# A change to a kernel

A Trainium2 kernel in raw Bass. Each change is traced through the code before it is run; then its result is given, and at the end why.

## The inputs

From the reference program:

~~~python
D_MODEL = 1024
BATCH = 1
SEQ = 256
DEPTH = 2
GRID_W = 64
NA_HEADS = 8
NA_HEAD_DIM = 64
NA_WIDTH = NA_HEADS * NA_HEAD_DIM
NA_WIN_R = 8
NA_WIN_C = 16
DA_HEADS = 4
DA_HEAD_DIM = 64
DA_V_DIM = 2 * DA_HEAD_DIM
DA_WIDTH = DA_HEADS * DA_V_DIM
MIX_WIDTH = NA_WIDTH + DA_WIDTH
IN_COLS = 4 * NA_WIDTH + 4 * DA_WIDTH
Q_BLOCK = 128
T5_BUCKETS = 32
T5_MAX_EXACT = 8
T5_MAX_DIST = 128
NORM_EPS = 1e-6
SUBLN_EPS = 1e-5
N_MEM = 256
N_MIXERS = 3
HEAD_DIM = 64
MIX_HEADS = 12
MIX_WIDTH_2 = MIX_HEADS * HEAD_DIM
XA_HEADS = 4
XA_WIDTH = XA_HEADS * HEAD_DIM
OUT_IN = MIX_WIDTH_2 + XA_WIDTH
ROPE_THETA = 500000.0
ROT_DIM = HEAD_DIM // 4
LN_EPS = 1e-5
RMS_EPS = 1e-6
DEEPNORM_ALPHA = (2.0 * DEPTH) ** 0.25
DEEPNORM_BETA = (8.0 * DEPTH) ** -0.25
NSA_KV_HEADS = 4
NSA_GROUP = MIX_HEADS // NSA_KV_HEADS
NSA_KV_WIDTH = NSA_KV_HEADS * HEAD_DIM
CMP_LEN = 32
CMP_STRIDE = 16
CMP_HIDDEN = 128
SEL_BLOCK = 64
SEL_TOPK = 16
WINDOW = 512
NSA_QBLOCK = 32
MLA_Q_RANK = 256
MLA_V = 64
def setup_inputs(seed=0):
    out = dict(first_inputs(seed))
    for name, value in second_inputs(seed + 1).items():
        if name != "x":
            out[name + "_2"] = value
    return out
def setup_inputs(seed=0):
    import zlib
    import numpy as np
    out = dict(_drawn_inputs(seed))
    spreads = {}
    factors = {'norm_g': 3.612,
     'na_rpb': 4.175,
     'subln_g': 8.0,
     'final_g': 4.54,
     'nsa_cmp_pe_2': 5.167,
     'mla_q_norm_2': 8.0,
     'mla_kv_norm_2': 8.0,
     'moe_b_grp_2': 7.693,
     'moe_b_exp_2': 6.194}
    for name, (base, spread) in spreads.items():
        noise = np.random.default_rng([zlib.crc32(name.encode()), seed]).standard_normal(out[name].shape)
        drawn = base * np.exp(spread * noise) if base else spread * noise
        out[name] = __import__('jax').numpy.asarray(drawn.astype(out[name].dtype))
    for name, factor in factors.items():
        out[name] = (out[name] * factor).astype(out[name].dtype)
    return out
~~~

## The kernel

This version passes the check below. Parts that the changes do not touch are left out, as marked.

~~~python
import math
from contextlib import ExitStack
import concourse.bass as bass
# ... lines 4 to 9 stand in the diff
AX = mybir.AxisListType
P = 128
S = 256
D = 1024
NC = D // P
NEG = -1.0e30
LOW = -3.0e38
# ... lines 17 to 22 stand in the diff
NBLK = -(-S // CAP)
def I(fn, *args, **kw):
    return lambda: fn(*args, **kw)
class Queue:
    def __init__(self, sem):
        self.sem = sem
# ... lines 29 to 31 left out
    def wait(self, *toks):
        for tok in toks:
            for sem, value in tok:
                if self.known.get(id(sem), 0) < value:
                    self.known[id(sem)] = value
                    self.todo.append(lambda e, sem=sem, value=value: e.wait_ge(sem, value))
    def run(self, fn, *toks):
        self.wait(*toks)
        self.n += 1
        sem = self.sem
        self.todo.append(lambda e: fn().then_inc(sem, 1))
        return [(sem, self.n)]
    def quiet(self, fn, *toks):
        self.wait(*toks)
        self.todo.append(lambda e: fn())
    def dma(self, dst, src, sem, *toks):
        self.wait(*toks)
        self.todo.append(lambda e: e.dma_start(dst, src).then_inc(sem, 16))
    def flag(self, ap, most, *toks):
        box = []
        self.wait(*toks)
        self.todo.append(lambda e: box.append(e.value_load(ap, min_val=0, max_val=most)))
# ... lines 54 to 57 left out
    def end(self, limit):
        if self.n:
            self.wait([(self.sem, self.n)])
# ... lines 61 to 63 left out
        def branch(e):
            with e.If(box[0] > limit):
                for fn in body:
                    fn(e)
        self.todo.append(branch)
        if self.n:
            self.wait([(self.sem, self.n)])
        self.n += 1
        sem = self.sem
        self.todo.append(lambda e: e.sem_inc(sem, 1))
        return [(sem, self.n)]
    def emit(self, eng):
        for fn in self.todo:
            fn(eng)
class Buf:
    def __init__(self, mem):
        self.ap = mem[tuple(slice(None) for _ in mem.shape)]
        self.free = []
# ... lines 82 to 85 left out
    def get(self):
        b = self.bufs[self.i % len(self.bufs)]
        self.i += 1
        return b
def build_program(nc, T, out):
    with ExitStack() as ctx:
        def sb(name, shape, dt=F32):
            return ctx.enter_context(nc.sbuf_tensor(name, shape, dt))
        def sem(name):
            return ctx.enter_context(nc.semaphore(name))
# ... lines 96 to 107 stand in the diff
        mkT = sb("mkT", [P, 2, 2, S])
        mv = sb("mv", [P, 2, 2, S])
        gb = sb("gb", [P, 2, D])
        small = sb("small", [P, 1024])
        st = sb("st", [P, 1536])
        ident = sb("ident", [P, P])
        caus = sb("caus", [P, S])
# ... lines 115 to 121 stand in the diff
            cols[0] += n
            assert cols[0] <= 1536
            return st[:, cols[0] - n:cols[0]]
        scol = [0]
        def keep(n):
            scol[0] += n
            assert scol[0] <= 1024, scol
            return small[:, scol[0] - n:scol[0]]
        nload = [0]
        def load(pairs, *toks, q=None):
            s = sem(f"s_l{nload[0]}")
            nload[0] += 1
            for dst, src in pairs:
# ... lines 135 to 146 stand in the diff
                w_unit(src, c0, n, k * i, k)
        def by_cols(src, c0, n):
            for i in range(0, n, 256):
                w_unit(src, c0 + i, min(256, n - i))
        def kv_unit(h2):
            def f(slot):
                v = slot[:, :].rearrange("p (c k j d) -> p c k j d", c=NC, k=2, j=2)
# ... lines 154 to 165 stand in the diff
                by_rows(T["w_in"][l], 2048 * a + 1024, 512)
# ... lines 167 to 176 stand in the diff
                kv_unit(0)
                kv_unit(1)
                by_rows(w, 1280, 512)
# ... lines 180 to 195 stand in the diff
                    by_cols(T["moe_w_up_2"][l, e], 0, 512)
                if e:
# ... lines 198 to 220 stand in the diff
                fn = I(nc.tensor.matmul, out_ap, l, r, start=(i == 0), stop=(i == len(pairs) - 1))
                if i == len(pairs) - 1:
                    return pe.run(fn)
                pe.quiet(fn)
        def flip(out_ap, in_ap):
            k = in_ap.shape[0]
            return I(nc.tensor.transpose, out_ap, in_ap, ident[0:k, 0:k])
        turn = [0]
        def evac(out_ap, in_ap, *toks, scale=None, eng=None):
            turn[0] += 1
            if eng is None:
                eng = act if turn[0] % 2 else dve
            if eng is act:
                return act.run(I(nc.scalar.activation, out_ap, in_ap, ACT.Copy, scale=1.0 if scale is None else scale), *toks)
            if scale is None:
                return dve.run(I(nc.vector.tensor_copy, out_ap, in_ap), *toks)
            return dve.run(I(nc.vector.tensor_scalar, out_ap, in_ap, scale, None, ALU.mult), *toks)
        def flip_all(src, dst, nch, *toks, gain=None):
            got = []
            for c2 in range(0, nch, 2):
                n = min(2, nch - c2)
                b = ringT.get()
                pe.wait(b.free, *toks)
                for i in range(n):
                    for t in range(2):
                        fn = flip(b.ap[:, (i * 2 + t) * P:(i * 2 + t + 1) * P], src[:, t, (c2 + i) * P:(c2 + i + 1) * P])
                        if i == n - 1 and t == 1:
                            tok = pe.run(fn)
                        else:
                            pe.quiet(fn)
                if gain is None:
                    b.free = evac(dst[:, c2:c2 + n, :], b.ap[:, 0:n * S].rearrange("p (c s) -> p c s", c=n), tok)
                else:
                    for i in range(n):
                        b.free = dve.run(I(nc.vector.tensor_scalar,
# ... lines 256 to 261 stand in the diff
            return pool.run(I(nc.gpsimd.tensor_tensor, out_ap, out_ap, mhalf[0:out_ap.shape[0], 0:n], ALU.pow), t1, t_const)
        def row_rstd(src_of, n, eps, *toks):
            ssq, rstd = stat(2), stat(2)
            for t in range(2):
                junk = ringSb.get()
                tok = act.run(I(nc.scalar.activation,
                    junk.ap[:, :, :].rearrange("p a b -> p (a b)")[:, 0:n] if n <= 512 else xn.ap[:, t, 0:n],
                    src_of(t), ACT.Square, accum_out=ssq[:, t:t + 1]), junk.free, xn.free, *toks)
# ... lines 270 to 276 left out
        ng = keep(16)
        nag = keep(128)
        inv = keep(24)
        lamc = keep(2)
        t_x = load([(x[:, :, :], T["x"][0].rearrange("(t p) d -> p t d", p=P))], q=sp)
# ... lines 282 to 289 stand in the diff
                      for i, n in enumerate(names)])
        sub = gb[:, 0, 0:256]
        t_sub = load([(sub, T["subln_g"].rearrange("l d -> (l d)").partition_broadcast(P))])
        t5 = keep(4)
        oneh = ringSb.bufs[0]
        t_t5 = load([(t5[0:32, :], T["t5_table"]), (oneh.ap[0:32, :, :].rearrange("p a b -> p (a b)"), T["c_onehot"])])
        lam, t1 = [], []
        t_lams = []
        for l in range(DEPTH):
            li = 0.8 - 0.6 * math.exp(-0.3 * l)
            d2, e2, lm = stat(2), stat(2), stat(1)
            for i in range(2):
# ... lines 302 to 304 left out
                t1 = dve.run(I(nc.vector.tensor_tensor_reduce,
                    junk, lamv[:, 256 * i + 64 * l:256 * i + 64 * l + 64],
                    lamv[:, 256 * i + 128 + 64 * l:256 * i + 192 + 64 * l], 1.0, 0.0, ALU.mult, ALU.add,
                    d2[:, i:i + 1]), t_lam, t1)
            t1 = act.run(I(nc.scalar.activation, e2, d2, ACT.Exp), t1)
            t1 = dve.run(I(nc.vector.tensor_scalar, lm, e2[:, 0:1], e2[:, 1:2], li, ALU.subtract, ALU.add), t1)
            lam.append(lm)
            t_lams.append(t1)
            t_sub = pool.run(I(nc.gpsimd.tensor_scalar,
                sub[:, 128 * l:128 * l + 128], sub[:, 128 * l:128 * l + 128], 1.0 - li, None, ALU.mult), t_sub)
        def attention(jobs):
            def scores(j):
                j["E"], j["sum"], j["tE"] = [], [], []
                for q, k in j["parts"]:
                    b = ringA.get()
                    bs = b.ap.rearrange("p (t k) -> p t k", t=2)
                    pe.wait(b.free, *j["toks"])
                    for t in range(2):
                        n = P if j["causal"] and t == 0 else S
                        fn = I(nc.tensor.matmul, bs[:, t, 0:n], q(t), k[:, 0:n], start=True, stop=True)
                        tok = pe.run(fn) if t else pe.quiet(fn)
                    mx, nm, sm = stat2("mx"), stat2("nm"), stat2("sm")
                    if j["bias"]:
                        z = ringSb.get()
                        src = z.ap
# ... lines 330 to 335 left out
                    else:
                        z = b
                        src = bs
                        tok2 = dve.run(I(nc.vector.tensor_reduce, mx.ap, bs, AX.X, ALU.max), tok, mx.free)
                    tok3 = dve.run(I(nc.vector.tensor_scalar, nm.ap, mx.ap, -j["scale"], None, ALU.mult), tok2, nm.free)
                    mx.free = tok3
                    E = ringE.get()
# ... lines 343 to 352 left out
            def turned(j):
                E = j["E"][0]
# ... lines 355 to 378 left out
                pe.wait(b.free, tE)
                todo = [(0, 0), (0, 1), (1, 1)] if j["causal"] else [(0, 0), (0, 1), (1, 0), (1, 1)]
                for i, (kc, t) in enumerate(todo):
                    fn = flip(b.ap[:, (kc * 2 + t) * P:(kc * 2 + t + 1) * P], E.ap[:, t, kc * P:(kc + 1) * P])
                    tok = pe.run(fn) if i == len(todo) - 1 else pe.quiet(fn)
# ... lines 384 to 386 left out
                if j["causal"]:
                    tok = evac(pf[:, 0:S], b.ap[:, 0:S], tok, PT.free, eng=act)
                    tok = evac(pf[:, S + P:2 * S], b.ap[:, S + P:2 * S], tok, PT.free, eng=act)
# ... lines 390 to 393 left out
            def values(j):
                b = ringO.get()
                PT, dv = j["PT"], j["dv"]
                pe.wait(b.free, j["tPT"])
                for t in range(2):
                    kcs = [0] if j["causal"] and t == 0 else [0, 1]
                    tok = group([(PT.ap[:, kc, t * P:(t + 1) * P], j["v"](kc)) for kc in kcs], b.ap[:, t * dv:(t + 1) * dv])
# ... lines 401 to 410 left out
        pairs = {}
        def stat2(name):
            if name not in pairs:
                pairs[name] = Ring([Buf(stat(2)) for _ in range(4)])
            return pairs[name].get()
# ... lines 416 to 445 stand in the diff
                tk = evac(dst(t), ps, tok)
                got.extend(tk)
# ... lines 448 to 456 stand in the diff
        for l in range(DEPTH):
# ... lines 458 to 465 stand in the diff
                for h in range(4):
                    b = ringA.get()
                    t1 = group([(t5[0:32, h:h + 1].broadcast_to([32, P]), oneh.ap[0:32, :, :].rearrange("p a b -> p (a b)"))], b.ap, b.free, t_t5)
                    b.free = evac(u5[:, 512 * h:512 * h + 512], b.ap, t1)
                    t_u5 = t_u5 + b.free
                oneh.free = t1
                scr = nc.dram_tensor("t5_scratch", (P, 2048), F32, kind="Internal").ap()
                t_y = load([(scr, u5)], t_u5, q=pool)
                t_v5 = load([(v5[:, :, :], bass.AP(scr.tensor, 127, [[2047, P], [512, 4], [1, 384]]))], t_y, q=pool)
                rscr = nc.dram_tensor("rpb_scratch", (64, 2 * 8 * 7 * 128), F32, kind="Internal").ap()
# ... lines 476 to 479 left out
                                [[2 * 8 * 7 * 128 - 1, 64], [128, 6], [1, 64]]))
                        for r in range(2) for h in range(8)], t_nat, t_rp, q=pool)
            for h in range(8):
                t_bias = pool.run(I(nc.gpsimd.tensor_tensor,
                    bias[:, h], bias[:, h], nam.unsqueeze(1).broadcast_to([P, 6, 64]), ALU.add), t_b, t_const)
# ... lines 485 to 505 stand in the diff
                    gv, gv, sub[:, 128 * l:128 * l + 128].unsqueeze(1).broadcast_to([P, 4, 128]), ALU.mult), t_gate, t_sub)
            jobs = []
            t_out = []
            for h in range(8):
                def finish(ps, r, tok, h=h):
                    for t in range(2):
                        c = slice(64 * h, 64 * h + 64)
                        tk = dve.run(I(nc.vector.scalar_tensor_tensor,
                            out=y[:, t, c], in0=ps[:, t, :], scalar=r.ap[:, t:t + 1], in1=sg[:, t, c],
                            op0=ALU.mult, op1=ALU.mult), tok, t_pr, t_y)
                    r.free = tk
                    t_out.extend(tk)
                    return tk
                o, c = 64 * (h % 2), h // 2
                jobs.append(dict(
                    parts=[(lambda t, o=o, c=c: qk[o:o + 64, c, t * P:(t + 1) * P], qk[o:o + 64, 4 + c, :])],
                    bias=lambda t, h=h: bias[:, h, 2 - 2 * t:6 - 2 * t, :].rearrange("p m k -> p (m k)"),
                    causal=False, scale=1.0, lam=None, v=lambda kc, h=h: vv[:, kc, 64 * h:64 * h + 64], dv=64,
                    toks=[t_pr, t_bias], finish=finish))
            for h in range(4):
                def finish(ps, r, tok, h=h):
                    ssq, rstd = stat2("ssq"), stat2("rstd")
                    junk = ringSb.get()
                    for t in range(2):
                        tk = act.run(I(nc.scalar.activation, junk.ap[:, t, 0:128], ps[:, t, :], ACT.Square,
# ... lines 531 to 534 left out
                    c = slice(512 + 128 * h, 640 + 128 * h)
                    for t in range(2):
                        tk2 = dve.run(I(nc.vector.scalar_tensor_tensor,
                            out=y[:, t, c], in0=ps[:, t, :], scalar=rstd.ap[:, t:t + 1], in1=sg[:, t, c],
# ... lines 539 to 542 left out
                jobs.append(dict(
                    parts=[(lambda t, s=s, h=h: qk[64 * s:64 * s + 64, 8 + h, t * P:(t + 1) * P],
# ... lines 545 to 550 left out
            def add(t, half, ps, tok):
                c = slice(512 * half, 512 * half + 512)
                tk = dve.run(I(nc.vector.tensor_tensor, x[:, t, c], ps, x[:, t, c], ALU.add), tok)
                t_new.extend(tk)
                return tk
            t_new = []
            project_out(t_out, add)
            t_x = t_new
            t_y = hT.free
        rstd, tok = row_rstd(lambda t: x[:, t, :], D, 1e-6, t_x)
        t_g = load([(gb[:, 0, :], T["final_g"].partition_broadcast(P))], t_out)
        for t in range(2):
            t_x = dve.run(I(nc.vector.scalar_tensor_tensor,
                out=x[:, t, :], in0=x[:, t, :], scalar=rstd[:, t:t + 1], in1=gb[:, 0, :], op0=ALU.mult, op1=ALU.mult), tok, t_g)
        gb_free = t_x
        xn.free = tok
# ... lines 567 to 570 left out
        for l in range(DEPTH):
            g, _ = cols_T(256, memT, mkT[:, l], None, t_mT)
            got = []
# ... lines 574 to 578 left out
        t1 = load([(pos_i[:, :], T["posT"])])
        t1 = dve.run(I(nc.vector.tensor_copy, posf, pos_i[:, :]), t1)
# ... lines 581 to 598 left out
        t_trig = act.run(I(nc.scalar.activation, trig, ang, ACT.Sin), t2)
# ... lines 600 to 613 left out
        def layer_norm(i, j, t_z, z):
# ... lines 615 to 617 left out
            for t in range(2):
                bs = stat(12)
# ... lines 620 to 623 left out
            got = []
            for t in range(2):
                tk = dve.run(I(nc.vector.tensor_scalar, z[:, t, :], z[:, t, :], mv2[:, 2 * t:2 * t + 1], rstd[:, t:t + 1],
                                                           ALU.subtract, ALU.mult), tok)
                tk = dve.run(I(nc.vector.tensor_tensor, z[:, t, :], z[:, t, :], gb[:, 0, :], ALU.mult), tk, t_gl)
                got = got + dve.run(I(nc.vector.tensor_tensor, x[:, t, :], z[:, t, :], gb[:, 1, :], ALU.add), tk)
            gb_free_box[0] = got
            return got
        gb_free_box = [gb_free]
        def cross_jobs(l, q_of, t_q, t_ok, t_out):
            jobs = []
            for h in range(4):
                def finish(ps, r, tok, h=h):
                    for t in range(2):
                        c = slice(768 + 64 * h, 832 + 64 * h)
                        tk = dve.run(I(nc.vector.tensor_scalar, y[:, t, c], ps[:, t, :], r.ap[:, t:t + 1], None, ALU.mult), tok, t_ok)
                    r.free = tk
                    t_out.extend(tk)
                    return tk
                o, c = 64 * (h % 2), h // 2
                jobs.append(dict(parts=[(lambda t, o=o, c=c: q_of[o:o + 64, c, t * P:(t + 1) * P], mkT[o:o + 64, l, c, :])],
                                 bias=None, causal=False, scale=1.0, lam=None, v=lambda kc, h=h: mv[:, l, kc, 64 * h:64 * h + 64],
                                 dv=64, toks=[t_q, t_mem], finish=finish))
            return jobs
        def cbias(t):
            return caus[:, P:S] if t == 0 else caus[:, :]
        def moe(l, t_x):
            tail = v5[:, :, :].rearrange("p h m -> p (h m)")[:, 512:1536]
            rw = tail[:, 0:160].rearrange("p (c n) -> p c n", n=20)
            rb = tail[:, 160:180]
            below, ones, iota = tail[:, 192:320], tail[:, 320:448], tail[:, 448:448 + CAP]
            t_rw = load([(rw[:, :, 0:4], T["moe_w_grp_2"][l].rearrange("(c p) n -> p c n", p=P)),
                         (rw[:, :, 4:20], T["moe_w_exp_2"][l].rearrange("(c p) n -> p c n", p=P)),
# ... lines 657 to 662 stand in the diff
                tok = group([(hT.ap[:, c, t * P:(t + 1) * P], rw[:, c, :]) for c in range(NC)], b.ap[:, 20 * t:20 * t + 20], b.free, t_rw, t_T)
            t_logit = tok
            W = tail[:, 576:1024]
            used = [0]
            def tmp(*dims):
# ... lines 668 to 675 left out
            chain = [tok + t_rw + t_const]
            def v(fn):
                chain[0] = dve.run(fn, chain[0])
            lg = tmp(2, 20)
            v(I(nc.vector.tensor_tensor, lg, b.ap[:, 0:40].rearrange("p (t n) -> p t n", t=2),
                                        rb.unsqueeze(1).broadcast_to([P, 2, 20]), ALU.add))
# ... lines 682 to 686 left out
            def softmax4(src):
                m, ee, s, r, p = tmp(2), tmp(2, 4), tmp(2), tmp(2), tmp(2, 4)
                v(I(nc.vector.tensor_reduce, m, src, AX.X, ALU.max))
                v(I(nc.vector.tensor_tensor, ee, src, m.unsqueeze(2).broadcast_to([P, 2, 4]), ALU.subtract))
                chain[0] = act.run(I(nc.scalar.activation, ee, ee, ACT.Exp), chain[0])
                v(I(nc.vector.tensor_reduce, s, ee, AX.X, ALU.add))
# ... lines 693 to 726 left out
            pe.wait(b.free, chain[0])
# ... lines 728 to 742 left out
            G = qf[:, 2 * GS + 1024:6 * GS + 1024].rearrange("p (e n) -> p e n", e=4)
# ... lines 744 to 747 left out
            def block(blk, get, put, t_free, t_z):
# ... lines 749 to 780 left out
                def up(i):
                    g, e = i // 4, i % 4
                    xs = slice(CAP * g, CAP * g + CAP)
                    def product(bank):
                        for f2 in range(0, 4, 2):
                            u, w, tw = get(2 * P)
# ... lines 787 to 804 left out
                def down(i):
                    g, e = i // 4, i % 4
                    hh, hhf, t_h = state[i]
                    if e == 0:
                        pe.wait(byr[0].free, byr[1].free)
                    for f2 in range(0, 4, 2):
                        ud, wd, td = get(1024, 2)
                        pe.wait(t_h, td)
                        for half in range(2):
                            for f in range(2):
                                fn = I(nc.tensor.matmul, byr[half].ap[0:CAP, :], hhf[:, CAP * (f2 + f):CAP * (f2 + f) + CAP],
# ... lines 816 to 820 left out
                    if e == 3:
                        yg = yg2[g % 2]
                        for half in range(2):
                            t_y = act.run(I(nc.scalar.activation, yg[:, 512 * half:512 * half + 512], byr[half].ap[0:CAP, :], ACT.Copy),
# ... lines 825 to 827 left out
                def scatter(g):
                    yg = yg2[g % 2]
                    got = []
                    for t in range(2):
                        for half in range(2):
# ... lines 833 to 840 left out
                            got = got + b.free
# ... lines 842 to 854 left out
            before = [b.free for b in bufs]
# ... lines 856 to 870 left out
            def get(n, chunks=NC):
                k = state["n"]
                state["n"] += 1
                w = rooms[k % 2].rearrange("p (c n) -> p c n", n=n)
                sp.dma(w, order[k % len(order)], s_rooms[k % 2], state["free"][k % 2])
                return k, w, [(s_rooms[k % 2], 16 * (k // 2 + 1))]
# ... lines 877 to 883 left out
            for b, f in zip(bufs, before):
                b.free = f + t_past
            t_z = t_z + t_past
            hT.free = t_z
            t_nat_box[0] = t_tail[0] = t_z
            return layer_norm(l, 1, t_z, z)
        t_tail = [t_out]
        count_i = ctx.enter_context(nc.sbuf_tensor("count_i", [P, 1], I32))
        t_nat_box = [t_nat]
        def residual(l, t_out):
            t_z = []
            def add(t, half, ps, tok):
                c = slice(512 * half, 512 * half + 512)
                tk = dve.run(I(nc.vector.scalar_tensor_tensor, out=xn.ap[:, t, c], in0=x[:, t, c], scalar=ALPHA, in1=ps,
                                                              op0=ALU.mult, op1=ALU.add), tok, xn.free)
                t_z.extend(tk)
# ... lines 900 to 906 stand in the diff
        dve.wait(t_nat)
        for G in range(2):
            def use(t, ps, tok, G=G):
                dst = QN[:, t, 384 * G:384 * G + 384].rearrange("p (i g d) -> p g i d", i=3, g=2)
# ... lines 911 to 923 stand in the diff
                tk = evac(QN[:, t, 768 + 256 * k:1024 + 256 * k], ps[:, 0:256], tok, eng=act)
                t_n.extend(tk)
# ... lines 926 to 941 stand in the diff
        w1 = [weights(P, 16) for _ in range(2)]
        hid = sg[:, 0, 800:960]
        w2 = sg[:, 0, 400:528].rearrange("p (j d) -> p j d", j=2)
        t_w2 = load([(w2, T["nsa_cmp_w2_2"][0].rearrange("j n d -> n j d"))], t_trig)
        hb = stat(2)
        t_hid = []
        for j in range(2):
            b = ringA.get()
            tok = group([(w1[i // 16][1][64 * j:64 * j + 64, i % 16, :],
                          kc[64 * j:64 * j + 64, :, i:i + 241:16]) for i in range(32)], b.ap[:, 0:80], b.free,
                        w1[0][2], w1[1][2], t_pe)
            t1 = act.run(I(nc.scalar.activation, hb[:, j:j + 1], b.ap[:, 64:65], ACT.Copy), tok)
            b.free = act.run(I(nc.scalar.activation,
                hid[:, 80 * j:80 * j + 64], b.ap[:, 0:64], ACT.Silu, bias=hb[:, j:j + 1]), t1, t_trig)
            t_hid = t_hid + b.free
        for u, _, _ in w1:
            done(u, tok)
# ... lines 959 to 961 left out
        for h in range(4):
            tok = group([(hidv[:, 0, h, 0:15], w2[:, 0, :])], b.ap[0:15, 64 * h:64 * h + 64], b.free, t_hid, t_w2)
        b.free = t1 = evac(kcn[0:15, :], b.ap[0:15, 0:256], tok, t_trig, eng=act)
        t1 = rope(kcn[0:15, :].rearrange("p (t h d) -> p t h d", t=1, h=4), 4, 8, 0, sg[:, 1, 512:1024], slice(2, 3), 15, t1)
        kcT = sg[:, 1, 160:192].rearrange("p (c n) -> p c n", c=2)
        b = ringT.get()
        for c in range(2):
            tok = pe.run(flip(b.ap[:, 16 * c:16 * c + 15], kcn[0:15, 128 * c:128 * c + 128]), b.free, t1)
        b.free = t_kcT = evac(kcT[:, :, 0:15], b.ap[:, 0:32].rearrange("p (c n) -> p c n", c=2)[:, :, 0:15], tok, eng=act)
        vb = xn.ap[:, 0, 0:768].rearrange("p (c n) -> p c n", c=3)
        t_vb = pool.run(I(nc.gpsimd.memset, vb, 0.0), xn.free)
# ... lines 973 to 984 left out
        b1.free = b2.free = t_v
# ... lines 986 to 995 left out
        toks = []
# ... lines 997 to 1026 left out
        for c in range(3):
# ... lines 1028 to 1032 left out
            b.free = tok = evac(pcT, b.ap[:, 0:S], tok, pt.free)
            b = ringO.get()
            for t in range(2):
                tok2 = group([(pcT[:, t * P:(t + 1) * P], vb[:, c, :])], b.ap[:, t * S:(t + 1) * S], b.free, tok, t_v)
            pt.free = tok2
            b.free = evac(y[:, :, 256 * c:256 * c + 256], b.ap.rearrange("p (t n) -> p t n", t=2), tok2, hT.free, t_y)
            t_c = t_c + b.free
        t_oc = t_c
        xn.free = t_EC + tok2
        jobs = []
        t_out2 = []
        last = {}
        for h in range(12):
            for k in range(2):
                def finish(ps, r, tok, h=h, k=k):
                    c = slice(64 * h, 64 * h + 64)
                    for t in range(2):
                        tk = dve.run(I(nc.vector.tensor_scalar, r.ap[:, t:t + 1], r.ap[:, t:t + 1], gates[:, t, 3 * h + 1 + k:3 * h + 2 + k], None, ALU.mult), tok)
                    for t in range(2):
                        tk = dve.run(I(nc.vector.scalar_tensor_tensor,
                            out=y[:, t, c], in0=ps[:, t, :], scalar=r.ap[:, t:t + 1], in1=y[:, t, c], op0=ALU.mult, op1=ALU.add),
                            tk, t_oc, last.get(h, []))
                    r.free = tk
                    last[h] = tk
                    t_out2.extend(tk)
                    return tk
                g = h // 3
                jobs.append(dict(parts=[(qT(h), qk[64 * (g % 2):64 * (g % 2) + 64, 6 + 2 * k + g // 2, :])], bias=cbias, causal=True,
                                 scale=1.0, lam=None, v=lambda kc, k=k, g=g: vv[:, kc, 256 * k + 64 * g:256 * k + 64 * g + 64], dv=64,
                                 toks=[t_qT, t_n], finish=finish))
        jobs += cross_jobs(0, xqT, t_xq, t_y, t_out2)
        attention(jobs)
# ... lines 1065 to 1079 stand in the diff
        rk, tok2 = row_rstd(lambda t: cn[:, t, 256:384], 128, 1e-6, got)
        for t in range(2):
            dve.run(I(nc.vector.tensor_scalar, cn[:, t, 0:256], cn[:, t, 0:256], rq[:, t:t + 1], None, ALU.mult), tok1)
            t1 = dve.run(I(nc.vector.tensor_scalar, cn[:, t, 256:384], cn[:, t, 256:384], rk[:, t:t + 1], None, ALU.mult), tok2)
        cT = sg[:, 1, 192:960].rearrange("p (c s) -> p c s", c=3)
        t_cT = flip_all(cn, cT, 3, t1, t_qg, gain=qg)
        kr = xn.ap[:, :, 0:96]
        t1 = pool.run(I(nc.gpsimd.memset, kr[:, :, 0:64], 0.0), xn.free)
        t1 = t1 + act.run(I(nc.scalar.activation, kr[:, :, 64:96], cn[:, :, 384:416], ACT.Copy), got, xn.free)
        t1 = rope(kr[:, :, 64:96].rearrange("p t (h d) -> p t h d", h=1), 1, 16, 8, xn.ap[:, 0, 128:1024], slice(0, 2), P, t1)
        b = ringT.get()
        for t in range(2):
            tok = pe.run(flip(b.ap[0:96, t * P:(t + 1) * P], kr[:, t, :]), b.free, t1)
        krT = xn.ap[:, 1, 256:512]
        b.free = t_kr = evac(krT[64:96, :], b.ap[64:96, 0:S], tok, eng=act)
        QM = nat[:, 0:2304].rearrange("p (t n) -> p t n", t=2)
        t_qn = []
        for i in range(2):
            u, wq, tw = weights(576, 2)
            for k in range(2):
                c0 = 288 * k
                for t in range(2):
                    b = ringA.get()
                    tok = group([(cT[:, c, t * P:(t + 1) * P], wq[:, c, c0:c0 + 288]) for c in range(2)], b.ap[:, 0:288], b.free, tw, t_cT)
                    b.free = evac(QM[:, t, 576 * i + c0:576 * i + c0 + 288], b.ap[:, 0:288], tok, t_nat_box[0])
                    t_qn.extend(b.free)
            done(u, tok)
        u, wk, tw = weights(P, 12)
        def KT(h, p0, p1, n=1):
            m = hT.ap[p0:p1, h:h + n, :] if h < 8 else qk[p0:p1, 4 + h:4 + h + n, :]
            return m if n > 1 else m.rearrange("p a s -> p (a s)")
        t_k = []
        for h2 in range(0, 12, 2):
# ... lines 1113 to 1126 left out
        t1 = rope(QM.rearrange("p t (h d) -> p t h d", d=96)[:, :, :, 64:96], 12, 16, 8, gb.rearrange("p a b -> p (a b)"), slice(0, 2), P, t_qn, gb_free_box[0])
        gb_free_box[0] = t1
        t_q = []
        for h2 in range(0, 12, 2):
# ... lines 1131 to 1136 left out
        xn.free = t_k
        jobs = []
        t_out3 = []
        for h in range(12):
# ... lines 1141 to 1147 left out
            jobs.append(dict(parts=[(lambda t, h=h: qk[0:96, h, t * P:(t + 1) * P], KT(h, 0, 96))], bias=cbias, causal=True,
                             scale=1.0 / math.sqrt(96.0), lam=None, v=lambda kc, h=h: vv[:, kc, 64 * h:64 * h + 64], dv=64,
# ... lines 1150 to 1152 left out
        hT.free = t_out3
        t_nat_box[0] = t_q
        t_x = residual(1, t_out3)
        t_x = moe(1, t_x)
        s_out = sem("s_out")
        sp.dma(out[0].rearrange("(t p) d -> p t d", p=P), x[:, :, :], s_out, t_x)
        sp.wait([(s_out, 16)])
# ... lines 1160 to 1179 left out
def shape_constants():
# ... lines 1181 to 1185 left out
    lo = np.clip(col - 8, 0, 48)[:, None]
# ... lines 1187 to 1189 left out
    tok = (np.arange(2)[None, :] * P + np.arange(P)[:, None])[:, :, None]
# ... lines 1191 to 1230 left out
~~~

## The check

Each version is built for the chip and then run in the instruction-level simulator with its race detector on. The run must end, and the outputs must be finite and agree with the reference within bounds. A version can fail by a data race, a semaphore race, a deadlock, NaN or inf, wrong values, a read of memory that it has not written, or a refusal by the build. The simulator fills memory that was never written with NaN and refuses most reads of bytes that still belong to an earlier tile.

## Change 1, to the kernel above

~~~diff
--- before.py
+++ after.py
@@ -4,6 +4,7 @@
 import numpy as np
 from concourse import mybir
 F32 = mybir.dt.float32
+F32R = mybir.dt.float32r
 I32 = mybir.dt.int32
 ALU = mybir.AluOpType
 ACT = mybir.ActivationFunctionType
@@ -17,6 +18,7 @@
 DEPTH = 2
 ALPHA = (2.0 * DEPTH) ** 0.25
 NSLOT = 10
+NLAND = 6
 MASK_COLS = 64
 E_N = 16
 CAP = 96
@@ -96,12 +98,16 @@
         pe, dve, act, pool, sp = (Queue(sem("s_" + n)) for n in ("pe", "dve", "act", "pool", "sp"))
         banks = [Buf(ctx.enter_context(nc.psum_tensor(f"ps{i}", [P, 512], F32))) for i in range(8)]
         ringA, ringT, ringO = Ring(banks[0:4]), Ring(banks[4:6]), Ring(banks[6:8])
+        shared = [("hT", [P, NC, S]), ("xn", [P, 2, D]), ("vy", [P, 4, D])] + \
+                 [(f"w{i}", [P, 2048]) for i in range(NLAND, NSLOT)]
+        with ExitStack() as first:
+            halves = {n: first.enter_context(nc.sbuf_tensor(n + "_r", shape, F32R)) for n, shape in shared}
+        plain = {n: sb(n, shape) for n, shape in shared}
+        hT, xn, vy = Buf(plain["hT"]), Buf(plain["xn"]), plain["vy"]
+        hT_r, xn_r, vy_r = halves["hT"], halves["xn"], halves["vy"]
+        vv, y, y_r = vy[:, 0:2, :], vy[:, 2:4, :], vy_r[:, 2:4, :]
         x = sb("x", [P, 2, D])
-        hT = Buf(sb("hT", [P, NC, S]))
-        xn = Buf(sb("xn", [P, 2, D]))
         qk = sb("qk", [P, 16, S])
-        vy = sb("vy", [P, 4, D])
-        vv, y = vy[:, 0:2, :], vy[:, 2:4, :]
         sg = sb("sg", [P, 2, D])
         nat = sb("nat", [P, 3072])
         v5 = sb("v5", [P, 4, 384])
@@ -115,7 +121,8 @@
         ringSb = Ring([Buf(sb(f"sb{i}", [P, 2, S])) for i in range(3)])
         ringE = Ring([Buf(sb(f"e{i}", [P, 2, S])) for i in range(4)])
         ringP = Ring([Buf(sb(f"p{i}", [P, 2, S])) for i in range(2)])
-        slots = [sb(f"w{i}", [P, 2048]) for i in range(NSLOT)]
+        slots = [sb(f"w{i}", [P, 2048]) for i in range(NLAND)] + [plain[f"w{i}"] for i in range(NLAND, NSLOT)]
+        split_w = [halves[f"w{i}"] for i in range(NLAND, NSLOT)]
         slot_sem = [sem(f"s_w{i}") for i in range(NSLOT)]
         cols = [0]
         def stat(n):
@@ -135,12 +142,13 @@
                 (q or act).dma(dst, src, s, *toks)
             return [(s, 16 * len(pairs))]
         units = []
+        kind = ["split"]
         def w_unit(src, c0, n, k0=0, k=None):
             k = k or src.shape[0] // P
             def f(slot):
                 return [(slot[:, 0:k * n].rearrange("p (c n) -> p c n", n=n),
                          src.rearrange("(c p) n -> p c n", p=P)[:, k0:k0 + k, c0:c0 + n])]
-            units.append(f)
+            units.append((f, kind[0], k * n))
         def by_rows(src, c0, n):
             k = src.shape[0] // P // 2
             for i in range(2):
@@ -154,12 +162,12 @@
                 return [(v[:, :, k, j, :], T["nsa_w_in_2"][0].rearrange("(c p) n -> p c n", p=P)
                          [:, :, 768 + 256 * j + 128 * h2 + 64 * k:832 + 256 * j + 128 * h2 + 64 * k])
                         for j in range(2) for k in range(2)]
-            units.append(f)
+            units.append((f, kind[0], 2048))
         def cmp_unit(i):
             def f(slot):
                 return [(slot[64 * j:64 * j + 64, :].rearrange("p (l n) -> p l n", l=16),
                          T["nsa_cmp_w1_2"][0, j].rearrange("(l d) n -> d l n", d=64)[:, 16 * i:16 * i + 16]) for j in range(2)]
-            units.append(f)
+            units.append((f, kind[0], 2048))
         for l in range(DEPTH):
             for a in range(2):
                 by_cols(T["w_in"][l], 2048 * a, 1024)
@@ -167,10 +175,12 @@
                 by_rows(T["w_in"][l], 2048 * a + 1536, 512)
             for u in range(2):
                 by_rows(T["w_out"][l], 512 * u, 512)
+        kind[0] = "plain"
         for l in range(DEPTH):
             by_cols(T["mem_w_kv_2"][l], 0, 512)
         for l in range(DEPTH):
             if l == 0:
+                kind[0] = "split"
                 w = T["nsa_w_in_2"][0]
                 by_rows(w, 0, 384)
                 by_rows(w, 384, 384)
@@ -180,16 +190,21 @@
                 by_rows(w, 1792, 512)
                 w_unit(w, 2304, 36)
                 w_unit(w, 2340, 256)
+                kind[0] = "plain"
                 cmp_unit(0)
                 cmp_unit(1)
             else:
+                kind[0] = "split"
                 by_rows(T["mla_w_in_2"][0], 0, 416)
                 w_unit(T["mla_w_in_2"][0], 416, 256)
+                kind[0] = "plain"
                 w_unit(T["mla_w_uq_2"][0], 0, 576)
                 w_unit(T["mla_w_uq_2"][0], 576, 576)
                 w_unit(T["mla_w_ukv_2"][0], 0, 1536)
+            kind[0] = "split"
             for u in range(2):
                 by_rows(T["w_out_2"][l], 512 * u, 512)
+            kind[0] = "wide"
             for e in range(E_N + 1):
                 if e < E_N:
                     by_cols(T["moe_w_gate_2"][l, e], 0, 512)
@@ -198,23 +213,55 @@
                     by_rows(T["moe_w_down_2"][l, e - 1], 0, 1024)
         landed = [0] * NSLOT
         ready = {}
+        at = {}
+        fetched = [0]
         taken = [0]
-        def fetch(u, toks):
-            if u < len(units):
-                k = u % NSLOT
-                for dst, src in units[u](slots[k]):
+        pair_free = [[], []]
+        def fetch(k, toks):
+            u = fetched[0]
+            if u < len(units) and (k < NLAND or units[u][1] == "wide"):
+                fetched[0] += 1
+                for dst, src in units[u][0](slots[k]):
                     sp.dma(dst, src, slot_sem[k], toks)
                     landed[k] += 16
                 ready[u] = [(slot_sem[k], landed[k])]
+                at[u] = k
+            elif k >= NLAND:
+                pair_free[(k - NLAND) // 2] = pair_free[(k - NLAND) // 2] + toks
+        def widen():
+            before = [pair_free[0], pair_free[1]]
+            pair_free[0] = pair_free[1] = []
+            for k in range(NLAND, NSLOT):
+                fetch(k, before[(k - NLAND) // 2])
         def weights(n=None, chunks=NC):
             u = taken[0]
             taken[0] += 1
-            w = slots[u % NSLOT]
+            w = slots[at[u]]
             if n:
                 w = w[:, 0:chunks * n].rearrange("p (c n) -> p c n", n=n)
             return u, w, ready[u]
         def done(u, toks):
-            fetch(u + NSLOT, toks)
+            fetch(at[u], toks)
+        parted = {}
+        def split_unit(u):
+            if u < len(units) and units[u][1] == "split" and u not in parted:
+                i = len(parted) % 2
+                hi, lo = split_w[2 * i], split_w[2 * i + 1]
+                n = units[u][2]
+                w = slots[at[u]]
+                tok = act.run(I(nc.scalar.activation, hi[:, 0:n], w[:, 0:n], ACT.Copy), ready[u], pair_free[i])
+                tok = dve.run(I(nc.vector.tensor_tensor, lo[:, 0:n], w[:, 0:n], hi[:, 0:n].bitcast(F32), ALU.subtract), tok)
+                pair_free[i] = []
+                done(u, tok)
+                parted[u] = (i, hi, lo, tok)
+        def split_weights(n, chunks=NC):
+            u = taken[0]
+            taken[0] += 1
+            split_unit(u)
+            split_unit(u + 1)
+            i, hi, lo, tok = parted[u]
+            hi, lo = (w[:, 0:chunks * n].rearrange("p (c n) -> p c n", n=n) for w in (hi, lo))
+            return i, hi, lo, tok
         def group(pairs, out_ap, *toks):
             pe.wait(*toks)
             for i, (l, r) in enumerate(pairs):
@@ -256,6 +303,35 @@
                             dst[:, c2 + i, :], b.ap[:, i * S:(i + 1) * S], gain[:, c2 + i:c2 + i + 1], None, ALU.mult), tok)
                 got = got + b.free
             return got
+        def flip_split(src, lo, *toks, gain=None):
+            got = []
+            lo4 = lo.rearrange("p t (c s) -> p c t s", s=P)
+            for c2 in range(0, NC, 2):
+                b = ringT.get()
+                pe.wait(b.free, *toks)
+                for i in range(2):
+                    for t in range(2):
+                        fn = flip(b.ap[:, (i * 2 + t) * P:(i * 2 + t + 1) * P], src[:, t, (c2 + i) * P:(c2 + i + 1) * P])
+                        tok = pe.run(fn) if i + t == 2 else pe.quiet(fn)
+                if gain is None:
+                    tok = act.run(I(nc.scalar.activation, hT_r[:, c2:c2 + 2, :], b.ap.rearrange("p (c s) -> p c s", c=2), ACT.Copy), tok)
+                    b.free = dve.run(I(nc.vector.tensor_tensor, lo4[:, c2:c2 + 2], b.ap.rearrange("p (c t s) -> p c t s", c=2, t=2),
+                                       hT_r[:, c2:c2 + 2, :].bitcast(F32).rearrange("p c (t s) -> p c t s", t=2), ALU.subtract), tok)
+                else:
+                    for i in range(2):
+                        c, ps = c2 + i, b.ap[:, i * S:(i + 1) * S]
+                        tk = act.run(I(nc.scalar.activation, hT_r[:, c, :], ps, ACT.Copy, scale=gain[:, c:c + 1]), tok)
+                        b.free = dve.run(I(nc.vector.scalar_tensor_tensor, out=lo4[:, c], in0=ps.rearrange("p (t s) -> p t s", t=2),
+                                           scalar=gain[:, c:c + 1], in1=hT_r[:, c, :].bitcast(F32).rearrange("p (t s) -> p t s", t=2),
+                                           op0=ALU.mult, op1=ALU.subtract), tk)
+                got = got + b.free
+            return got
+        def halves_of(lo):
+            def hi_part(c, t=None):
+                return hT_r[:, c, :] if t is None else hT_r[:, c, t * P:(t + 1) * P]
+            def lo_part(c, t=None):
+                return lo[:, :, c * P:(c + 1) * P] if t is None else lo[:, t, c * P:(c + 1) * P]
+            return hi_part, lo_part
         def rsqrt(out_ap, in_ap, mul, eps, *toks):
             n = in_ap.shape[1]
             t1 = pool.run(I(nc.gpsimd.tensor_scalar, out_ap, in_ap, mul, eps, ALU.mult, ALU.add), *toks)
@@ -282,8 +358,8 @@
         t_const = t_mh + load([(ident[:, :], T["c_ident"]), (caus[:, :], T["c_caus"]), (nam, T["c_na"]),
                                (cmadd, T["c_cmadd"]), (cmone, T["c_cmone"]), (inv, T["c_inv"]),
                                (ng, T["norm_gT"])])
-        for u in range(NSLOT):
-            fetch(u, [])
+        for k in range(NLAND):
+            fetch(k, [])
         lamv = keep(512)
         names = ("lambda_q1", "lambda_k1", "lambda_q2", "lambda_k2")
         t_lam = load([(lamv[:, 128 * i:128 * i + 128], T[n].rearrange("l d -> (l d)").partition_broadcast(P))
@@ -416,30 +492,50 @@
         def cols_T(n, rhs, dst, scale, *toks):
             got = []
             for c2 in range(0, n // P, 2):
-                u, w, tw = weights(S)
                 b = ringA.get()
-                for i in range(2):
-                    tok = group([(w[:, c, i * P:(i + 1) * P], rhs[:, c, :]) for c in range(NC)],
-                                b.ap[:, i * S:(i + 1) * S], b.free, tw, *toks)
-                done(u, tok)
+                if isinstance(rhs, tuple):
+                    j, hi, lo, tw = split_weights(S)
+                    for i in range(2):
+                        m = slice(i * P, (i + 1) * P)
+                        tok = group([p for c in range(NC) for p in
+                                     ((hi[:, c, m], rhs[0](c)), (hi[:, c, m], rhs[1](c)), (lo[:, c, m], rhs[0](c)))],
+                                    b.ap[:, i * S:(i + 1) * S], b.free, tw, *toks)
+                    pair_free[j] = tok
+                else:
+                    u, w, tw = weights(S)
+                    for i in range(2):
+                        tok = group([(w[:, c, i * P:(i + 1) * P], rhs[:, c, :]) for c in range(NC)],
+                                    b.ap[:, i * S:(i + 1) * S], b.free, tw, *toks)
+                    done(u, tok)
                 b.free = evac(dst[:, c2:c2 + 2, :], b.ap.rearrange("p (c s) -> p c s", c=2), tok, scale=scale)
                 got = got + b.free
             return got, tok
         def rows(n, lhs, use, *toks, parts=2):
             bs = [ringA.get(), ringA.get()]
             nch = NC // parts
+            split = isinstance(lhs, tuple)
             for i in range(parts):
-                u, w, tw = weights(n, nch)
+                if split:
+                    j, hi, lo, tw = split_weights(n, nch)
+                else:
+                    u, w, tw = weights(n, nch)
                 for t in range(2):
                     pe.wait(bs[t].free, tw, *toks)
-                    for k in range(nch):
-                        c = nch * i + k
-                        fn = I(nc.tensor.matmul, bs[t].ap[:, 0:n], lhs[:, c, t * P:(t + 1) * P], w[:, k, :],
-                               start=(c == 0), stop=(c == NC - 1))
-                        tok = pe.run(fn) if k == nch - 1 else pe.quiet(fn)
+                    if split:
+                        ops = [p for k in range(nch) for c in (nch * i + k,) for p in
+                               ((lhs[0](c, t), hi[:, k, :]), (lhs[0](c, t), lo[:, k, :]), (lhs[1](c, t), hi[:, k, :]))]
+                    else:
+                        ops = [(lhs[:, nch * i + k, t * P:(t + 1) * P], w[:, k, :]) for k in range(nch)]
+                    for k, (l, r) in enumerate(ops):
+                        last = k == len(ops) - 1
+                        fn = I(nc.tensor.matmul, bs[t].ap[:, 0:n], l, r, start=(i == 0 and k == 0), stop=(i == parts - 1 and last))
+                        tok = pe.run(fn) if last else pe.quiet(fn)
                     if i == parts - 1:
                         bs[t].free = use(t, bs[t].ap[:, 0:n], tok)
-                done(u, tok)
+                if split:
+                    pair_free[j] = tok
+                else:
+                    done(u, tok)
             return tok
         def copy_rows(dst, got):
             def use(t, ps, tok):
@@ -448,9 +544,10 @@
                 return tk
             return use
         def project_out(t_y, add):
-            t_T = flip_all(y, hT.ap, NC, t_y, hT.free)
+            act.wait(hT.free)
+            t_T = flip_split(y, y_r, t_y)
             for half in range(2):
-                tok = rows(512, hT.ap, lambda t, ps, tok, half=half: add(t, half, ps, tok), t_T)
+                tok = rows(512, halves_of(y_r), lambda t, ps, tok, half=half: add(t, half, ps, tok), t_T)
             hT.free = tok
         t_nat = t_vv = t_sg = []
         t_qk = []
@@ -458,8 +555,9 @@
             rstd, tok = row_rstd(lambda t: x[:, t, :], D, 1e-6, t_x)
             for t in range(2):
                 t1 = dve.run(I(nc.vector.tensor_scalar, xn.ap[:, t, :], x[:, t, :], rstd[:, t:t + 1], None, ALU.mult), tok, t_x)
-            t_h = flip_all(xn.ap, hT.ap, NC, t1, hT.free, t_const, gain=ng[:, 8 * l:8 * l + 8])
-            xn.free = t_h
+            act.wait(hT.free, t_const)
+            t_h = flip_split(xn.ap, xn_r, t1, t_const, gain=ng[:, 8 * l:8 * l + 8])
+            h2 = halves_of(xn_r)
             if l == 0:
                 u5 = y[:, :, :].rearrange("p a b -> p (a b)")
                 t_u5 = []
@@ -485,21 +583,21 @@
             t_pr = []
             for a in range(2):
                 for i in range(2):
-                    g, tok = cols_T(512, hT.ap, qk[:, 8 * a + 4 * i:8 * a + 4 * i + 4, :], 0.125 if i == 0 else None, t_h, t_qk)
+                    g, tok = cols_T(512, h2, qk[:, 8 * a + 4 * i:8 * a + 4 * i + 4, :], 0.125 if i == 0 else None, t_h, t_qk)
                     t_pr = t_pr + g
                 got = []
                 act.wait(t_vv)
                 dve.wait(t_vv)
-                rows(512, hT.ap, copy_rows(lambda t: vv[:, t, 512 * a:512 * a + 512], got), t_h)
+                rows(512, h2, copy_rows(lambda t: vv[:, t, 512 * a:512 * a + 512], got), t_h)
                 t_pr = t_pr + got
                 t_gate = []
                 def silu(t, ps, tok, a=a):
                     tk = act.run(I(nc.scalar.activation, sg[:, t, 512 * a:512 * a + 512], ps, ACT.Silu), tok, t_sg)
                     t_gate.extend(tk)
                     return tk
-                tok = rows(512, hT.ap, silu, t_h)
+                tok = rows(512, h2, silu, t_h)
                 t_pr = t_pr + t_gate
-            hT.free = tok
+            hT.free = xn.free = tok
             for t in range(2):
                 gv = sg[:, t, 512:1024].rearrange("p (h d) -> p h d", h=4)
                 t_G = pool.run(I(nc.gpsimd.tensor_tensor,
@@ -657,6 +755,7 @@
                          (rb[:, 0:4], T["moe_b_grp_2"][l].partition_broadcast(P)),
                          (rb[:, 4:20], T["moe_b_exp_2"][l].partition_broadcast(P)),
                          (below, T["c_below"]), (ones, T["c_ones"]), (iota, T["c_iota"])], t_tail[0])
+            widen()
             t_T = flip_all(x, hT.ap, NC, t_x, hT.free)
             b = ringT.get()
             for t in range(2):
@@ -900,7 +999,10 @@
                 return tk
             project_out(t_out, add)
             return layer_norm(l, 0, t_z, xn.ap)
-        t_T = flip_all(x, hT.ap, NC, t_x, hT.free)
+        act.wait(hT.free)
+        dve.wait(xn.free)
+        t_T = flip_split(x, xn_r, t_x)
+        h2 = halves_of(xn_r)
         QN = nat[:, 0:2560].rearrange("p (t n) -> p t n", t=2)
         t_n = []
         act.wait(t_nat)
@@ -911,13 +1013,13 @@
                 tk = evac(dst, ps.rearrange("p (g i d) -> p g i d", g=2, i=3), tok, scale=0.125)
                 t_n.extend(tk)
                 return tk
-            rows(384, hT.ap, use, t_T)
+            rows(384, h2, use, t_T)
         kc = qk[:, 10:16, :].rearrange("p a b -> p (a b)")[:, 0:5 * 272].rearrange("p (h s) -> p h s", h=5)
         t_kc = pool.run(I(nc.gpsimd.memset, kc, 0.0), t_out)
         t_pe = load([(kc[64 * j:64 * j + 64, 4, 0:32], T["cmp_peT"][j]) for j in range(2)], t_kc)
         act.wait(t_kc)
         dve.wait(t_kc)
-        g, tok = cols_T(512, hT.ap, kc[:, 0:4, 0:S], None, t_T)
+        g, tok = cols_T(512, h2, kc[:, 0:4, 0:S], None, t_T)
         t_pe = t_pe + g
         for k in range(2):
             def use(t, ps, tok, k=k):
@@ -926,16 +1028,16 @@
                 tk = evac(vv[:, t, 256 * k:256 * k + 256], ps[:, 256:512], tok, tk, eng=act)
                 t_n.extend(tk)
                 return tk
-            rows(512, hT.ap, use, t_T)
+            rows(512, h2, use, t_T)
         gates = sg[:, 0, 700:772].rearrange("p (t n) -> p t n", t=2)
         def use(t, ps, tok):
             tk = act.run(I(nc.scalar.activation, gates[:, t, :], ps, ACT.Sigmoid), tok, t_trig)
             t_n.extend(tk)
             return tk
-        rows(36, hT.ap, use, t_T, parts=1)
+        rows(36, h2, use, t_T, parts=1)
         xqT = v5[:, :, :].rearrange("p h m -> p (h m)")[:, 0:512].rearrange("p (c s) -> p c s", c=2)
-        t_xq, tok = cols_T(256, hT.ap, xqT, 0.125, t_T, t_out)
-        hT.free = tok
+        t_xq, tok = cols_T(256, h2, xqT, 0.125, t_T, t_out)
+        hT.free = xn.free = tok
         t1 = rope(QN.rearrange("p t (h d) -> p t h d", d=64), 20, 8, 0, xn.ap.rearrange("p a b -> p (a b)"), slice(0, 2), P, t_n, xn.free)
         t_qT = flip_all(QN, qk[:, 0:10, :], 10, t1, t_out)
         xn.free = t_qT
@@ -1065,15 +1167,18 @@
         t_nat_box[0] = t_qT
         t_x = residual(0, t_out2)
         t_x = moe(0, t_x)
-        t_T = flip_all(x, hT.ap, NC, t_x, hT.free)
+        act.wait(hT.free)
+        dve.wait(xn.free)
+        t_T = flip_split(x, xn_r, t_x)
+        h2 = halves_of(xn_r)
         cn = sg[:, 0, 160:160 + 832].rearrange("p (t n) -> p t n", t=2)
         t_n = []
         act.wait(t_out2)
         dve.wait(t_out2)
         got = []
-        rows(416, hT.ap, copy_rows(lambda t: cn[:, t, :], got), t_T, t_trig)
-        t_xq, tok = cols_T(256, hT.ap, xqT, 0.125, t_T, t_out2)
-        hT.free = tok
+        rows(416, h2, copy_rows(lambda t: cn[:, t, :], got), t_T, t_trig)
+        t_xq, tok = cols_T(256, h2, xqT, 0.125, t_T, t_out2)
+        hT.free = xn.free = tok
         qg = keep(3)
         t_qg = load([(qg, T["mla_gT"])])
         rq, tok1 = row_rstd(lambda t: cn[:, t, 0:256], 256, 1e-6, got)
~~~

### Trace

1. Diff in order.
- `F32R` and `NLAND = 6` are added.
- `hT`, `xn`, `vy`, `w6`..`w9` are allocated as F32R in `first`, released, then allocated again as F32. `slots` keeps ten entries and `split_w` names the last four as F32R.
- `units` entries become (function, kind, columns).
- `fetch` takes a slot, and `pair_free`, `widen`, `split_unit`, `split_weights` are new.
- `flip_split` and `halves_of` are new: hi goes to `hT_r`, lo to `xn_r` or `y_r`.
- The prologue fetches 6 units instead of 10.
- `cols_T` and `rows` gain three-product paths.
- `project_out`, the first layers, NSA and MLA use the halves; `xn.free` now follows the last PE reader. `moe` calls `widen()`.

2. Do the two names cover the same bytes? `halves` is built in the order of `shared`, the context closes, and `plain` repeats the same order with 4-byte elements and equal shapes before any other SBUF allocation of the new block. A stack allocator returns the same addresses. Net SBUF growth is zero, since the old `hT`, `xn`, `vy` and `w6`..`w9` are replaced. The F32R handles are used after their context has closed. The printed lines show no check tied to that closing, so a small risk remains.

3. Is each F32R operand written before it is read? `hi[:, 0:n]` is written by ACT and `lo[:, 0:n]` by DVE from `w` minus `hi...bitcast(F32)`. For the 36-column unit n = 8*36 = 288, and `split_weights(36, 8)` reads 288. For by_rows 384, n = 4*384 = 1536, read as 4*384. For by_rows 416 it is 1664; for 256-column units, 2048. Every read is covered. Both matmul operands are F32R in all three products, and the output is fp32 in PSUM with at most 512 columns.

4. Unit bookkeeping. The prologue fetches units 0..5 into slots 0..5. The first `split_weights` calls `split_unit(0)`: pair 0 (w6, w7), then `done(0)` fetches unit 6 into slot 0. `split_unit(1)`: pair 1 (w8, w9), unit 7 into slot 1. The second call finds unit 1 parted and splits unit 2 into pair 0, with `pair_free[0] = tok` set by the consumer of unit 0. ACT waits on that token before writing hi, and DVE waits on ACT before writing lo. In `rows`, `pair_free[j]` is set after t = 1 and before the next call, so the same holds. SP refills a landing slot only after the DVE token, which itself follows the ACT read. No overwrite comes early.

5. Can the early split of u+1 deadlock? It waits for `ready[u+1]`, a DMA already queued, and for the PE token of u-1, already queued. Neither depends on the products of u. At the end of `w_in`, the first `w_out` unit is split before attention and stays in its pair, which attention does not touch in the printed lines. At a plain or wide unit the kind test stops the prefetch.

6. The wide phase. When `moe(0)` begins, all split units are done and the six landing slots hold the first six wide units. `widen()` adds four in w6..w9, each waiting on its pair's last PE token. When the next unit is not wide, `done` for slots 6..9 stores its tokens in `pair_free`, while slots 0..5 fetch the MLA units. After the last wide unit, six later units are resident and the first MLA split waits for both tenants of its pair. The rebinding `pair_free[0] = pair_free[1] = []` is harmless, since later updates build a new list with `+`. The order inside `moe`'s main loop and its `rooms` is left out.

7. `flip_split` over its own source. In `project_out`, src is y and lo is `y_r`. At c2 = 0 four transposes read columns 0..255 of both t; the DVE write covers `lo4[:, 0:2]`, the same columns, and waits for ACT, which waits for the last transpose. At c2 = 2 the columns are 256..511; at c2 = 6 they are 768..1023. No source column is lost before it is read. `i + t == 2` holds only for the fourth transpose, so `tok` is real.

8. Shapes. `lo[:, :, c*P:(c+1)*P]` is [128, 2, 128], 256 moving elements, the same order (t, s) as `hT_r[:, c, :]`. `lo4[:, c]` is [128, 2, 128] and matches the rearranged PSUM half. The four-dimensional subtract has three free dims, c, t, s, within what `s3s3d3_tt` names (three 3-D patterns). Each VectorE instruction has one PSUM tensor input, as the Trainium skill's PSUM page requires, because in1 is in SBUF.

9. PSUM sharing inside `flip_split`. Without gain, ACT reads the whole bank and DVE waits for it. With gain, trip i = 0 has ACT read columns 0..255 and DVE then read them with `tk`; trip i = 1 has ACT read columns 256..511 with only `tok`, already met. Thus ACT at i = 1 and DVE at i = 0 may read one bank together. The Trainium skill's PSUM page says that such read-read pairs collide on silicon even at disjoint columns. No byte is written by either, so no ordinary data race exists. The outcome depends on whether the race detector counts reads against reads. This stays open as the main doubt.

10. Bank reuse there: `b.free` is the DVE token of i = 1, which follows ACT of i = 1 and DVE of i = 0. The next transposes into that bank are safe.

11. `xn` and `hT` lifetimes. In the first layers DVE writes `xn.ap`, PE transposes it, DVE replaces it by lo, and `hT.free = xn.free = tok` follows the gate product, the last reader. The next `row_rstd` waits on `xn.free`. In NSA the rope scratch in `xn` waits on `xn.free`. `residual` writes `xn` while `project_out` keeps lo in `y_r`, so they do not meet. `act.wait(hT.free)` and `dve.wait(xn.free)` cover the new writers. After `project_out`, `t_y = hT.free` is the PE token that also covers the lo reads of y.

12. Numbers. hi*hi + hi*lo + lo*hi omits only lo*lo, a second-order term. In `rows`, start is set only at i = 0, k = 0, and stop only at the last product, with separate banks for t. In `cols_T` the first group of a bank is complete before the second starts, so clearing the bits loses nothing.

13. Weighing. No ordering gap with a write, no missing writer and no queue cycle was found. The riskiest new write, lo over y, is closed by `tok` through ACT to DVE. What could still fail, in order of weight: the unordered ACT and DVE reads of one bank in the gain path, then a build objection to the released F32R handles. The forecast is a pass, with the bank conflict as the leading alternative.

Verdict before the run: it passes the check (chance of passing: 62 in 100).

### Result

The version failed with a data race.

~~~text
PsumBankConflict: PSUM bank conflict (core 0): DVE READ(ps4) and the earlier Activation READ(ps4) both use PSUM bank 4, partitions 0-31, and nothing orders them: the earlier instruction is Activation instruction #20 and engine DVE is only synchronized with Activation instructions through #19.
Prior Instruction I-15431 : ACT Activation out=[dt.float32r@hT_r_set+256:[[2048, 128], [1, 256]]] in=[dt.float32@ps4_set+256:[[512, 128], [1, 256]], 0, dt.float32@small_set+153:[[1024, 128], [1, 1]], 0] func=ActivationFunctionType.Copy  update:S[s_act]++1
Current Instruction I-13034 : DVE TensorScalarPtr wait:S[s_act]>=5 out=[dt.float32r@xn_r_set:[[2048, 128], [1024, 2], [1, 128]]] in=[dt.float32@ps4_set:[[512, 128], [1, 256]], dt.float32@small_set+152:[[1024, 128], [1, 1]], dt.float32@hT_r_set:[[2048, 128], [1, 256]]] op0=AluOpType.mult reverse0=False op1=AluOpType.subtract reverse1=False apply_transpose=False is_tensor_scalar_addr=False is_scalar_tensor_tensor=True is_tensor_tensor_scan=False negate_second_output=False  update:S[s_dve]++1
~~~

## Trying a fix

Step 9 found this: ACT instruction #20, the second trip's read of ps4 from +256 (gain column small+153), is unordered with the first trip's DVE read (small+152), which is synchronized only through #19. DVE must wait for the bank's second ACT read.

~~~diff
--- before.py
+++ after.py
@@ -322,4 +322,6 @@
                         c, ps = c2 + i, b.ap[:, i * S:(i + 1) * S]
                         tk = act.run(I(nc.scalar.activation, hT_r[:, c, :], ps, ACT.Copy, scale=gain[:, c:c + 1]), tok)
+                    for i in range(2):
+                        c, ps = c2 + i, b.ap[:, i * S:(i + 1) * S]
                         b.free = dve.run(I(nc.vector.scalar_tensor_tensor, out=lo4[:, c], in0=ps.rearrange("p (t s) -> p t s", t=2),
                                            scalar=gain[:, c:c + 1], in1=hT_r[:, c, :].bitcast(F32).rearrange("p (t s) -> p t s", t=2),
~~~

Both ACT reads of the bank now precede both DVE reads, because `tk` is the second ACT token. The last DVE token still sets `b.free`, so PE reuse of the bank stays ordered. Tokens, operands and space are unchanged, and no wait runs backwards. The first error appeared early, so the released F32R handles, the four-dimensional subtract or the slot traffic in the left-out part of `moe` could still hide a second fault. Chance of passing: 77 in 100.

The patched version passed the check.

The run confirms that ordering both ACT reads before both DVE reads clears the check; the patched version was not run on a chip. The patch cures the fault. It gives up only the overlap of the second ACT read with the first DVE read, which was the conflict. "DVE must wait for the bank's second ACT read" is too strong: ACT's second read could instead wait for DVE's first. "Tokens, operands and space are unchanged" is also not exact: the first DVE read now waits for the second ACT token instead of the first.

## Why change 1 failed

The rule that decides the case is that reads of one PSUM bank and quadrant by two engines need an order, even at disjoint columns. The message applies it, and the Trainium skill's PSUM page states it: ScalarE-read with VectorE-read raises `PSUM_COLLISION` and mostly returns wrong data. On a chip the results would be at risk whenever the reads overlap in time. Before the change, `flip_all` read each bank with one engine only.

The trace in hindsight. The forecast was wrong, although step 9 reached the exact pair and then stopped at "The outcome depends on whether the race detector counts reads against reads". The check's text does not say whether its detector counts such pairs, so that question was open; but the page that step 9 cites includes reads against reads, and should have tipped the forecast to a failure.

Step 13 kept the finding only as the leading alternative and forecast a pass because it found no gap "with a write", which is not the rule for PSUM banks.

Steps 2 and 13 also kept a doubt about the F32R handles used after `first` closes. The patched version has the same handles and passed, so that was no fault in this check.

To carry over. When a change lets two engines access one PSUM bank, check each access on one engine against the other engine's accesses, by bank and quadrant rather than by column. In a loop, include those of neighbouring trips. Two reads on different engines that nothing orders already count as a conflict.
